# A change to a kernel

A Trainium2 kernel in raw Bass. Each change is traced through the code before it is run; then its result is given, and at the end why.

## The inputs

From the reference program:

~~~python
D_MODEL = 1024
BATCH = 1
SEQ = 256
DEPTH = 2
N_MIXERS = 2
N_A_LAYERS = (DEPTH + N_MIXERS - 1) // N_MIXERS
N_B_LAYERS = DEPTH // N_MIXERS
ATTN_HEAD_DIM = 128
ATTN_HEADS = D_MODEL // ATTN_HEAD_DIM
MOBA_BLOCK = 256
MOBA_TOPK = 3
Q_CHUNK = 128
ROPE_THETA = 10000.0
SSM_EXPAND = 2
SSM_D_INNER = SSM_EXPAND * D_MODEL
SSM_HEAD_DIM = 64
SSM_HEADS = SSM_D_INNER // SSM_HEAD_DIM
SSM_GROUPS = 8
SSM_HEADS_PER_GROUP = SSM_HEADS // SSM_GROUPS
SSM_STATE = 128
SSM_CONV = 4
SSM_CHUNK = 128
SSM_CONV_DIM = SSM_D_INNER + 2 * SSM_GROUPS * SSM_STATE
SSM_IN_DIM = SSM_D_INNER + SSM_CONV_DIM + SSM_HEADS
D_FF = 2816
EPS = 1e-6
DEPTH_2 = 1
HG_HEADS = 8
HG_DK = 128
HG_DV = D_MODEL // HG_HEADS
HG_CHUNK = 64
RET_HEADS = 8
RET_DV = D_MODEL // RET_HEADS
RET_DK = RET_DV // 2
RET_CHUNK = 128
ROPE_BASE = 10000.0
HG_Q = HG_HEADS * HG_DK
HG_V = HG_HEADS * HG_DV
RET_Q = RET_HEADS * RET_DK
RET_V = RET_HEADS * RET_DV
D_IN = sum(SPLITS)
_drawn_inputs = setup_inputs
def setup_inputs(seed=0):
    out = dict(first_inputs(seed))
    for name, value in second_inputs(seed + 1).items():
        if name != "x":
            out[name + "_2"] = value
    return out
def setup_inputs(seed=0):
    import zlib
    import numpy as np
    out = dict(_drawn_inputs(seed))
    spreads = {}
    factors = {'attn_q_norm': 4.641,
     'attn_k_norm': 5.414,
     'ssm_conv_b': 3.041,
     'norm_g_2': 6.492,
     'b_ada_2': 6.115,
     'hg_lb_logits_2': 8.0,
     'hg_norm_g_2': 8.0,
     'ret_norm_g_2': 8.0}
    for name, (base, spread) in spreads.items():
        noise = np.random.default_rng([zlib.crc32(name.encode()), seed]).standard_normal(out[name].shape)
        drawn = base * np.exp(spread * noise) if base else spread * noise
        out[name] = __import__('jax').numpy.asarray(drawn.astype(out[name].dtype))
    for name, factor in factors.items():
        out[name] = (out[name] * factor).astype(out[name].dtype)
    return out
~~~

## The kernel

This version passes the check below. Parts that the changes do not touch are left out, as marked.

~~~python
from contextlib import ExitStack
import numpy as np
import concourse.bass as bass
from concourse import mybir
F32 = mybir.dt.float32
R32 = mybir.dt.float32r
I32 = mybir.dt.int32
U32 = mybir.dt.uint32
ALU = mybir.AluOpType
ACT = mybir.ActivationFunctionType
X_AXIS = mybir.AxisListType.X
P = 128
SEQ = 256
TT = SEQ // P
D = 1024
KD = D // P
# ... lines 17 to 26 left out
GROUPS = 8
# ... lines 28 to 40 left out
SLOTS = 3
# ... lines 42 to 48 left out
ROUND = 1.5 * 2.0 ** 23
def first_constants():
    i = np.arange(P)
    ident = np.eye(P)
    causal = np.where(i[None, :] <= i[:, None], 0.0, MASKED)
    runsum = (i[:, None] <= i[None, :]) * 1.0
    freq = np.broadcast_to(10000.0 ** (-np.arange(HALF) / HALF), (P, HALF))
    head = i[:, None]
    group_of_head = (head // HPG == np.arange(GROUPS)) * 1.0
    head_in_group = (head % HPG == np.arange(HPG)) * 1.0
    return np.concatenate([ident, causal, causal.T, runsum, np.ones((P, P)), freq, group_of_head, head_in_group],
                          1).astype(np.float32)
FIRST = {"ident": (0, P), "causal": (P, P), "causal_t": (2 * P, P), "runsum": (3 * P, P), "ones": (4 * P, P),
         "freq": (5 * P, HALF), "group_of_head": (5 * P + HALF, GROUPS), "head_in_group": (5 * P + HALF + GROUPS, HPG)}
FIRST_W = 5 * P + HALF + GROUPS + HPG
def second_constants():
    i = np.arange(P)
    s, t = i[:, None], i[None, :]
    own = i[:, None] // HG_C * HG_C + np.arange(HG_C)[None, :]
    masks = [s == own]
    for level in range(1, LEVELS + 1):
        b, h = 2 ** level, 2 ** (level - 1)
        masks.append((s // b == own // b) & (s % b < h) & (own % b >= h))
    masks = np.concatenate([m * 1.0 for m in masks], 1)
    gamma = np.log(1.0 - 2.0 ** (-5.0 - np.arange(RH)))
    rel = t - s
    decay = np.concatenate([np.where(rel >= 0, np.exp(g * np.maximum(rel, 0)), 0.0) * RDK ** -0.5 for g in gamma], 1)
    xi = np.concatenate([np.exp(gamma[2 * j + (i[:, None] >= RDK)] * (t + 1.0)) for j in range(RH // 2)], 1)
    zeta = np.exp(gamma[None, :] * (P - 1.0 - i[:, None])) * RDK ** -0.5
    inv = 1.0 / (10000.0 ** np.linspace(0.0, 1.0, RHALF))
    ang = np.arange(SEQ)[:, None] * inv.astype(np.float32).astype(np.float64)[None, :]
    cos = np.cos(ang).reshape(TT, P, RHALF).transpose(1, 0, 2).reshape(P, TT * RHALF)
    sin = np.sin(ang).reshape(TT, P, RHALF).transpose(1, 0, 2).reshape(P, TT * RHALF)
    keep = np.broadcast_to((np.arange(SEQ) % HG_C != 0) * 1.0, (P, SEQ))
    return np.concatenate([masks, decay, xi, zeta, cos, sin, keep], 1).astype(np.float32)
SECOND, _at = {}, 0
for _name, _w in (("levels", (LEVELS + 1) * HG_C), ("decay", RH * P), ("xi", RH // 2 * P), ("zeta", RH),
                  ("cos", TT * RHALF), ("sin", TT * RHALF), ("keep", SEQ)):
    SECOND[_name] = (_at, _w)
    _at += _w
SECOND_W = _at
ROWS, _at = {}, 0
for _name, _n in (("ffn1_norm", 16), ("mix_norm", 16), ("ffn2_norm", 16), ("norm_g_2", 8), ("ssm_norm", 16),
                  ("ssm_conv_b", 32), ("c_2", 8), ("hg_lb_logits_2", 16)):
    ROWS[_name] = (_at, _n)
    _at += _n
assert _at == P
# ... lines 96 to 101 stand in the diff
    FIRST_UNIT[_name] = UNITS
    UNITS += _n
def place(unit, step=0, per=0):
    return unit + per * step, unit % SLOTS, unit // SLOTS + per // SLOTS * step
def build(nc, w, out):
    with ExitStack() as ctx:
        sems = {}
        def sem(name):
            if name not in sems:
                sems[name] = ctx.enter_context(nc.semaphore(name))
            return sems[name]
        counts = {}
        def in_order(engine, name):
            def order(*instructions):
                for i in instructions:
                    i.then_inc(sem(name), 1)
# ... lines 118 to 124 stand in the diff
            assert offset + size <= nc.sbuf_usable_end, (name, offset + size - nc.sbuf_usable_end)
            return t, offset + -(-size // 64) * 64
        def keep(name, shape, dt=F32):
            t, top[0] = at(top[0], name, shape, dt)
            return t
        def region(start):
            end = [start]
            def take(name, shape, dt=F32):
                t, end[0] = at(end[0], name, shape, dt)
                return t
            return take, end
        x = keep("x", [P, TT, D])
        hT = keep("hT", [P, KD, 2, SEQ], R32)
        hT_hi, hT_lo = hT[:, :, 0, :], hT[:, :, 1, :]
        raw = keep("raw", [P, SLOTS, UNIT])
        w_hi = keep("w_hi", [P, SLOTS, UNIT], R32)
        w_lo = keep("w_lo", [P, SLOTS, UNIT], R32)
        ffn_tiles = top[0]
        silu_g = keep("silu_g", [P, TT, FC])
        hid = keep("hid", [P, TT, FC])
        hidT_hi = keep("hidT_hi", [P, 2, SEQ], R32)
        hidT_lo = keep("hidT_lo", [P, 2, SEQ], R32)
        const1 = keep("const1", [P, FIRST_W])
        cols = keep("cols", [P, P])
        taps = keep("taps", [P, P])
        sumsq = keep("sumsq", [P, 2, TT])
        meansq = keep("meansq", [P, TT])
        rstd = keep("rstd", [P, TT])
        half_rstd_and_use = keep("half_rstd_and_use", [P, TT + 1])
        half_rstd, table_use = half_rstd_and_use[:, 0:TT], half_rstd_and_use[:, TT:TT + 1]
        neg_half = keep("neg_half", [P, 2 * SH])
        gate2 = keep("gate2", [P, D])
        mod_cols = keep("mod_cols", [P, 16])
        gain2 = keep("gain2", [P, KD])
# ... lines 159 to 165 stand in the diff
            return const1[:, a:a + n]
        ident, ones = c1("ident"), c1("ones")
        def col(name, n, count=1):
            a = ROWS[name][0] + n
            return cols[:, a:a + count]
        start, start_end = region(WORK + 8192)
        rows_in = start("rows_in", [P, P])
        taps_in = start("taps_in", [P, P])
        pos_i = start("pos_i", [P, TT], I32)
        pos_f = start("pos_f", [P, TT])
        angle = start("angle", [P, 2, TT, HALF])
        turns = start("turns", [P, 2, TT, HALF])
        trig = start("trig", [P, 2, TT, HALF])
        norm, _ = region(WORK)
        xn = norm("xn", [P, TT, D])
        ffn, _ = region(WORK + 7 * 8192)
        hidT = ffn("hidT", [P, 2, SEQ])
        hidT_parts = ((hidT_hi, hidT_lo), (ffn("odd_hidT_hi", [P, 2, SEQ], R32), ffn("odd_hidT_lo", [P, 2, SEQ], R32)))
        SEEN = (slice(0, P), slice(P, 3 * P))
        r, r_end = region(WORK)
        oT_hi = (r("oT_hi", [P, 4, SEQ], R32), hT_hi[:, 4:8, :])
        oT_lo = (r("oT_lo", [P, 4, SEQ], R32), hT_lo[:, 4:8, :])
        r, r_end = region(WORK + 8192)
        late_start = (nc.sbuf_usable_end - 6 * 1024) // 64 * 64
        rope_c = {}
        late, _ = region(late_start)
        for name in ("q", "k"):
            for part in ("cos", "sin"):
                rope_c[name, part] = late(f"{name}_{part}", [P, TT, 2, HALF])
        gains = late("qk_gains", [P, 2, HD])
        qk = r("qk", [P, TT, 2 * D])
        v_sb = r("v_sb", [P, TT, D])
        qk_sq = r("qk_sq", [P, TT, 512])
        qk_ss = r("qk_ss", [P, TT, 2 * HEADS])
        qk_ms = r("qk_ms", [P, TT, 2 * HEADS])
        qk_rstd = r("qk_rstd", [P, TT, 2 * HEADS])
        rope_a = r("rope_a", [P, TT, 4, HD])
        rope_b = r("rope_b", [P, TT, 4, HD])
        qkT = r("qkT", [P, 2, 2, SEQ])
        prob = r("prob", [P, 2, 3 * P])
        probT = r("probT", [P, 2, 3 * P])
        top_s = r("top_s", [P, HEADS, TT])
        bias_s = r("bias_s", [P, HEADS, TT])
        sum_s = r("sum_s", [P, HEADS, TT])
        inv_s = r("inv_s", [P, HEADS, TT])
        assert max(r_end[0], start_end[0]) <= late_start
        r, r_end = region(WORK)
        conv = r("conv", [P, 2, 4, SEQ])
        r, r_end = region(WORK)
# ... lines 215 to 240 left out
        r, r_end = region(WORK)
# ... lines 242 to 315 left out
        def split_lo(dve, unit, step=0, per=0):
            if unit >= UNITS:
                return
            n, slot, _ = place(unit, step, per)
            dve.wait_ge(sem("hi_ready"), n + 1)
            to, src, hi = w_lo[:, slot, :], raw[:, slot, :], w_hi[:, slot, :]
            if unit == FIRST_UNIT["ssm_dt"]:
                to = step_weights(w_hi, slot)[:, :, SH:2 * SH]
                src, hi = (step_weights(part, slot)[:, :, 0:SH] for part in (raw, w_hi))
            dve.tensor_tensor(to, src, hi.bitcast(F32), ALU.subtract).then_inc(sem("lo_ready"), 1)
# ... lines 326 to 343 left out
        def linear_unit(pe, unit, k0, tiles, a_hi, a_lo, banks, ready=None):
            hi, lo = use_unit(pe, unit)
            for kk in range(4):
                k = k0 + kk
                if ready:
                    pe.wait_ge(sem(ready[0] + "_hi"), ready[1] + k + 1)
                for t in range(TT):
                    a = a_hi[:, k, t * P:(t + 1) * P]
                    pe.matmul(psum[:, banks[t], :], a, hi[:, kk, :], start=k == 0, stop=False)
                    pe.matmul(psum[:, banks[t], :], a, lo[:, kk, :], start=False, stop=False)
            for kk in range(4):
                k = k0 + kk
                if ready:
                    pe.wait_ge(sem(ready[0]), ready[1] + k + 1)
                for t in range(TT):
                    m = pe.matmul(psum[:, banks[t], :], a_lo[:, k, t * P:(t + 1) * P], hi[:, kk, :], start=False,
                                  stop=k == tiles - 1)
            m.then_inc(sem("unit_used"), 1)
        def last_by_tokens(pe, unit, tiles, a_hi, a_lo, banks, first_done):
            hi, lo = use_unit(pe, unit)
            for t in range(TT):
                to = psum[:, banks[t], :]
                for kk in range(4):
                    k = tiles - 4 + kk
                    a, b = a_hi[:, k, t * P:(t + 1) * P], a_lo[:, k, t * P:(t + 1) * P]
                    pe.matmul(to, a, hi[:, kk, :], start=False, stop=False)
                    pe.matmul(to, a, lo[:, kk, :], start=False, stop=False)
                    m = pe.matmul(to, b, hi[:, kk, :], start=False, stop=kk == 3)
                m.then_inc(sem("unit_used" if t else first_done), 1)
        def turned_chunk(pe, unit, banks, ready=None, between=None):
            for j in range(2):
                hi, lo = use_unit(pe, unit + j)
                tiles = [(c, psum[:, banks[c // 2], (c % 2) * SEQ:(c % 2 + 1) * SEQ], slice(c * P, (c + 1) * P))
                         for c in range(4)]
                for kk in range(4):
                    k = 4 * j + kk
                    if ready:
                        pe.wait_ge(sem(ready[0] + "_hi"), ready[1] + k + 1)
                    for c, to, cs in tiles:
                        pe.matmul(to, hi[:, kk, cs], hT_hi[:, k, :], start=k == 0 and c % 2 == 0, stop=False,
                                  skip_group_check=True)
                        pe.matmul(to, lo[:, kk, cs], hT_hi[:, k, :], start=False, stop=False, skip_group_check=True)
                for kk in range(4):
                    k = 4 * j + kk
                    if ready:
                        pe.wait_ge(sem(ready[0]), ready[1] + k + 1)
                    for c, to, cs in tiles:
                        m = pe.matmul(to, hi[:, kk, cs], hT_lo[:, k, :], start=False, stop=k == KD - 1,
                                      skip_group_check=True)
                m.then_inc(sem("unit_used"), 1)
                if j == 0 and between:
                    between()
        def joint_banks(c):
            b = 4 * (c % 2)
            return (b, b + 1, b + 2, b + 3)
# ... lines 399 to 416 stand in the diff
            if len(banks) == 4:
                return banks[k // 2]
            return banks[k if k < 2 else k // 2 + 1]
        def turned_x(n, k):
            at_ = (k % 2) * SEQ if k >= 2 or n == 4 else 0
            return psum[:, turned_x_bank(n, k), at_:at_ + SEQ]
        def last_of_bank(n, k):
            return k if k < 2 and n != 4 else k | 1
        def squares(act, n, parts=((0, 0), (0, 1), (1, 0), (1, 1))):
            for h, t in parts:
                if n:
                    act.wait_ge(sem("x_added"), 4 * (n - 1) + (2 * t + h if n in BY_TILE else 2 * h + t) + 1)
                else:
                    act.wait_ge(sem("x_in"), 16 * TT)
                cs = slice(512 * h, 512 * (h + 1))
                act.activation(xn[:, t, cs], x[:, t, cs], ACT.Square, scale=D ** -0.5, accum_out=sumsq[:, h, t:t + 1])\
                   .then_inc(sem("sumsq"), 1)
        HALVES = (slice(0, D // 2), slice(D // 2, D))
        def norm_act(act, n, gain, deferred, late_unit=UNITS):
            if not deferred:
                squares(act, n, [(0, 0), (1, 0), (0, 1)])
                for t, cs in ((0, HALVES[0]), (0, HALVES[1]), (1, HALVES[1])):
                    act.wait_ge(sem("rstd"), rstd_count(n, t))
                    act.activation(xn[:, t, cs], x[:, t, cs], ACT.Copy, scale=rstd[:, t:t + 1]).then_inc(sem("xn_act"), 1)
            if gain:
                hT_hi_tiles(act, n, gain, range(KD))
            if deferred:
                squares(act, n)
            split_hi(act, late_unit)
        def hT_hi_tiles(act, n, gain, ks):
            for k in ks:
                act.wait_ge(sem("xT"), KD * n + last_of_bank(n, k) + 1)
                act.activation(hT_hi[:, k, :], turned_x(n, k), ACT.Copy, scale=col(gain[0], gain[1] + k))\
                   .then_inc(sem("hT_hi"), 1)
        def hT_lo_tiles(dve, n, gain, ks):
            for k in ks:
                dve.wait_ge(sem("hT_hi"), KD * n + last_of_bank(n, k) + 1)
                dve.scalar_tensor_tensor(hT_lo[:, k, :], turned_x(n, k), col(gain[0], gain[1] + k),
                                         hT_hi[:, k, :].bitcast(F32), ALU.mult, ALU.subtract).then_inc(sem("hT"), 1)
        BY_TILE = (4, 6)
        def rstd_count(n, t=0):
            return n + sum(m < n for m in BY_TILE) + t + 1
        def tokenwise_norm_pool(pool, n):
            order = in_order(pool, "gpsimd_order")
            done = 4 * n
            pool.wait_ge(sem("sumsq"), done + 1)
            order(pool.tensor_scalar(meansq[:, 0:1], sumsq[:, 0, 0:1], 1.0, EPS, ALU.mult, ALU.add))
            pool.wait_ge(sem("sumsq"), done + 2)
            order(pool.tensor_tensor(meansq[:, 0:1], meansq[:, 0:1], sumsq[:, 1, 0:1], ALU.add))
            pool.tensor_tensor(rstd[:, 0:1], meansq[:, 0:1], neg_half[:, 0:1], ALU.pow).then_inc(sem("rstd"), 1)
# ... lines 467 to 487 left out
        def norm_dve(dve, n, gain, deferred, units=()):
# ... lines 489 to 493 left out
            if gain:
                all_first = n in (2, 3, 5)
                hT_lo_tiles(dve, n, gain, range(KD if all_first else 4))
                for unit in early:
                    split_lo(dve, unit)
                if not all_first:
                    hT_lo_tiles(dve, n, gain, range(4, KD))
            for unit in late:
                split_lo(dve, unit)
# ... lines 503 to 538 left out
        def ffn_sp(sp, f, names, layer):
# ... lines 540 to 550 left out
            def first_unit():
                dst = raw_unit(0)
                for k in (0, 2):
                    for side, src in enumerate((gate, up)):
# ... lines 555 to 574 left out
        def ffn_pe(pe, f, n, before_last=None):
            done = NFC * FFNS.index(f)
            first, second_, loop, last = ffn_units(f)
            def gate_and_up(u, c, parity, step=0, per=0, ready=False):
                banks = pair_banks(parity)
                for j in range(2):
                    n_, slot, _ = place(u + j, step, per)
                    hi, lo = (part[:, slot, :].rearrange("p (k n) -> p k n", k=4) for part in (w_hi, w_lo))
                    if u + j:
                        pe.wait_ge(sem("hi_ready"), n_ + 1)
                    for kk in range(4):
# ... lines 586 to 588 left out
                        if ready:
                            pe.wait_ge(sem("hT_hi"), KD * n + k + 1)
                        for t in range(TT):
                            pe.matmul(psum[:, banks[t], :], hT_hi[:, k, t * P:(t + 1) * P], hi[:, kk, :],
                                      start=k == 0, stop=False)
                    for kk in range(4):
                        k = 4 * j + kk
                        if ready:
                            pe.wait_ge(sem("hT"), KD * n + k + 1)
                        for t in range(TT):
                            pe.matmul(psum[:, banks[t], :], hT_lo[:, k, t * P:(t + 1) * P], hi[:, kk, :],
                                      start=False, stop=False)
                    pe.wait_ge(sem("lo_ready"), n_ + 1)
                    for kk in range(4):
                        k = 4 * j + kk
                        for t in range(TT):
                            m = pe.matmul(psum[:, banks[t], :], hT_hi[:, k, t * P:(t + 1) * P], lo[:, kk, :],
# ... lines 606 to 609 left out
            def down(u, c, parity, step=0, per=0, start=False):
# ... lines 611 to 613 left out
                hi, lo = (part[:, slot, :].rearrange("p (k n) -> p k n", k=2) for part in (w_hi, w_lo))
                for k in range(2):
                    for t in range(TT):
                        a, b = (part[:, k, t * P:(t + 1) * P] for part in hidT_parts[parity])
                        for h in range(2):
                            to, cs = psum[:, 4 + 2 * t + h, :], slice(512 * h, 512 * h + 512)
                            pe.matmul(to, a, hi[:, k, cs], start=start and k == 0, stop=False)
                            pe.matmul(to, a, lo[:, k, cs], start=False, stop=False)
                            m = pe.matmul(to, b, hi[:, k, cs], start=False, stop=False)
                m.then_inc(sem("unit_used"), 1)
            def last_down(u, c):
                hi, lo = (part[:, u % SLOTS, :].rearrange("p (k n) -> p k n", k=2) for part in (w_hi, w_lo))
                pe.wait_ge(sem("lo_ready"), u + 1)
                pe.wait_ge(sem("ffn_hidT"), done + c + 1)
                for part, (t, h) in enumerate(last_parts(f)):
                    to, cs = psum[:, 4 + 2 * t + h, :], slice(512 * h, 512 * h + 512)
                    for k in range(2):
                        a, b = (both[:, k, t * P:(t + 1) * P] for both in hidT_parts[c % 2])
                        pe.matmul(to, a, hi[:, k, cs], start=False, stop=False)
                        pe.matmul(to, a, lo[:, k, cs], start=False, stop=False)
                        m = pe.matmul(to, b, hi[:, k, cs], start=False, stop=k == 1)
                    m.then_inc(sem("unit_used" if part == 3 else "down_part"), 1)
            gate_and_up(first, 0, 0, ready=True)
# ... lines 637 to 696 left out
        def ffn_dve(dve, f, before_last=None, ada=None):
# ... lines 698 to 713 left out
            def hidden_lo(c, parity):
                dve.wait_ge(sem("ffn_hidT_hi"), done + c + 1)
                hi, lo = hidT_parts[parity]
                dve.tensor_tensor(lo[:, :, :], hidT[:, :, :], hi[:, :, :].bitcast(F32), ALU.subtract)\
                   .then_inc(sem("ffn_hidT"), 1)
            split_lo(dve, first + SLOTS)
            times_gate(0, 0)
            turn(0)
            split_lo(dve, first + 1 + SLOTS)
            split_lo(dve, second_ + SLOTS)
            hidden_lo(0, 0)
            times_gate(1, 1)
            split_lo(dve, second_ + 1 + SLOTS)
            turn(1)
            def chunk(u, c, parity, step=0, per=0, pieces=()):
                split_lo(dve, u + SLOTS, step, per)
# ... lines 730 to 734 left out
                split_lo(dve, u + 1 + SLOTS, step, per)
                split_lo(dve, u + 2 + SLOTS, step, per)
# ... lines 737 to 744 left out
            split_lo(dve, last + SLOTS)
# ... lines 746 to 748 left out
            split_lo(dve, last + 1 + SLOTS)
            hidden_lo(TAIL, TAIL % 2)
            split_lo(dve, last + 2 + SLOTS)
# ... lines 752 to 754 left out
            for part, (t, h) in enumerate(last_parts(f)):
# ... lines 756 to 874 left out
        def start_dve(dve):
# ... lines 876 to 880 left out
            def first_lo(k):
# ... lines 882 to 886 left out
                part = dve.tensor_tensor(w_lo[:, 0, cs], raw[:, 0, cs], w_hi[:, 0, cs].bitcast(F32), ALU.subtract)
# ... lines 888 to 896 left out
            split_lo(dve, 1)
            hT_lo_tiles(dve, 0, ("ffn1_norm", 0), (6, 7))
            split_lo(dve, 2)
        def rope_tables_dve(dve):
            dve.wait_ge(sem("trig"), 1)
            sin, cos = trig[:, 0, :, :], trig[:, 1, :, :]
            for g, name in enumerate(("q", "k")):
# ... lines 904 to 952 left out
        def attn_sp(sp):
            u = FIRST_UNIT["qkv"]
            for c, n0 in enumerate(QKV_COLUMNS):
# ... lines 956 to 959 left out
        def load_by_rows(sp, stage, name):
            u = FIRST_UNIT[stage]
            for j, (k0, n) in enumerate(BY_ROWS):
                load_unit(sp, u + j, [(raw_unit((u + j) % SLOTS)[:, k:k + 2, :], src)
                                      for k, src in halves_of(name, k0, 512 * n)])
        def attn_pe(pe):
            norm_pe(pe, 1, True)
            u = FIRST_UNIT["qkv"]
            for c in range(6):
                if c >= 2:
                    pe.wait_ge(sem("qkv_copied"), TT * (c - 1))
                for j in range(2):
                    linear_unit(pe, u + 2 * c + j, 4 * j, KD, hT_hi, hT_lo, pair_banks(c),
                                ("hT", KD * 1) if c == 0 else None)
# ... lines 974 to 976 left out
            def wo_tile(j, k, ts=range(TT), high=True, low=True):
                n = BY_ROWS[j][1]
                pe.wait_ge(sem("lo_ready" if low else "hi_ready"), u + j + 1)
                hi, lo = (part[:, (u + j) % SLOTS, :].rearrange("p (k n) -> p k n", k=4) for part in (w_hi, w_lo))
                pe.wait_ge(sem("oT"), k + 1)
                for t in ts:
# ... lines 983 to 986 left out
                    if low:
                        pe.matmul(to, a, lo[:, k % 4, :], start=False, stop=False)
# ... lines 989 to 1121 left out
        def attn_dve(dve):
            u = FIRST_UNIT["qkv"]
            norm_dve(dve, 1, ("mix_norm", 0), True, second_and_third("qkv"))
            for i in range(12):
# ... lines 1126 to 1129 left out
                if i < 11:
                    split_lo(dve, u + i + SLOTS)
# ... lines 1132 to 1139 left out
            for slot in range(12 - FIRST_SLOT, HEAD_SLOTS):
                bias_dve(dve, slot)
                low_of_o(dve, slot)
                if slot == 12 - FIRST_SLOT:
                    split_lo(dve, last + SLOTS)
                prob_dve(dve, slot)
                if slot == 9:
                    split_lo(dve, u + SLOTS)
            split_lo(dve, u + 1 + SLOTS)
# ... lines 1149 to 1208 left out
        def add_to_x(dve, stage, units, banks):
            u = FIRST_UNIT[stage]
            for h in range(2):
                for j in range(units - 1):
                    split_lo(dve, u + units * h + j + SLOTS)
                dve.wait_ge(sem("unit_used"), u + units * (h + 1))
                add_half(dve, h, banks[h])
                if h == 0:
                    split_lo(dve, u + units - 1 + SLOTS)
        def add_half(dve, h, banks, ts=range(TT)):
            cs = slice(512 * h, 512 * h + 512)
            for t in ts:
                dve.tensor_tensor(x[:, t, cs], psum[:, banks[t], :], x[:, t, cs], ALU.add).then_inc(sem("x_added"), 1)
# ... lines 1222 to 1224 left out
        ITEMS = GROUPS * TT
# ... lines 1226 to 1236 left out
        def ssm_sp(sp):
# ... lines 1238 to 1243 left out
            load_linear(sp, "ssm_z", "ssm_w_in", 0, (0, 4), DI // 512)
            for i, (h, q) in enumerate(OUT_UNITS):
# ... lines 1246 to 1248 left out
        def ssm_pe(pe):
# ... lines 1250 to 1254 left out
            def step_sizes():
                use_unit(pe, FIRST_UNIT["ssm_dt"])
                slot = FIRST_UNIT["ssm_dt"] % SLOTS
                for k in range(KD):
                    m = pe.matmul(psum[:, 6, :], w_hi[:, slot, 2 * SH * k:2 * SH * k + P], hT[:, k, :, :], start=k == 0,
# ... lines 1260 to 1270 left out
            for c in range(CHUNKS):
# ... lines 1272 to 1278 left out
                turned_chunk(pe, xbc_unit(c), (b, b + 1), ("hT", KD * 4) if c == 0 else None,
# ... lines 1280 to 1292 left out
            def z_unit(j):
# ... lines 1294 to 1298 left out
                hi, lo = use_unit(pe, FIRST_UNIT["ssm_z"] + j)
                for kk in range(4):
                    k = k0 + kk
                    for t in range(TT):
                        a, b = hT_hi[:, k, t * P:(t + 1) * P], hT_lo[:, k, t * P:(t + 1) * P]
                        pe.matmul(psum[:, t, :], a, hi[:, kk, :], start=k == 0, stop=False)
                        pe.matmul(psum[:, t, :], a, lo[:, kk, :], start=False, stop=False)
# ... lines 1306 to 1316 left out
            def outputs(i):
# ... lines 1318 to 1323 left out
                for hh in range(HPG):
                    for n, (weights, rows) in enumerate(parts):
# ... lines 1326 to 1342 left out
            for j in range(ITEMS // 2):
# ... lines 1344 to 1355 left out
            for i, (h, q) in enumerate(OUT_UNITS[:-1]):
                linear_unit(pe, FIRST_UNIT["ssm_out"] + i, 4 * q, KI, yT_hi, yT_lo, OUT_BANKS[h], ("yT", 0))
                if i == 0:
                    outputs(ITEMS - 2)
                    outputs(ITEMS - 1)
                    turn_y(1)
                    pe.wait_ge(sem("y"), ITEMS)
# ... lines 1363 to 1373 left out
        def ssm_act(act):
# ... lines 1375 to 1378 left out
            def copy_z(q):
                act.wait_ge(sem("unit_used"), FIRST_UNIT["ssm_z"] + 2 * q + 2)
# ... lines 1381 to 1391 left out
            for c in range(CHUNKS):
# ... lines 1393 to 1424 left out
                    exps(1)
                split_hi(act, u + 1 + SLOTS)
                if 1 <= c <= X_CHUNKS:
                    copy_rows(c - 1)
                if c == CHUNKS - 1:
                    cross_exps(1)
                for i in range(4):
                    tile = 4 * c + i
                    if tile == 4 * CHUNKS - 2:
                        split_hi(act, FIRST_UNIT["ssm_z"] + SLOTS)
                        copy_z(0)
                    act.wait_ge(sem("conv_out"), tile + 1)
                    if i == 0 and 2 <= c < X_CHUNKS:
                        act.wait_ge(sem("rows_ready"), c - 1)
                    to = xT[:, c % 2, i, :] if c < X_CHUNKS else bcT[:, tile - 4 * X_CHUNKS, :]
                    act.activation(to, conv[:, c % 2, i, :], ACT.Silu, bias=col("ssm_conv_b", tile))\
                       .then_inc(sem("xbc"), 1)
            def group_squares(q):
                if q < 2:
                    act.wait_ge(sem("y_gated_early"), q + 1)
                else:
                    act.wait_ge(sem("y_gated"), q - 1)
                for t in range(TT):
                    for g in (2 * q, 2 * q + 1):
                        cs = slice(GW * g, GW * (g + 1))
                        act.activation(z[:, t, cs], y[:, t, cs], ACT.Square, accum_out=y_ss[:, t, g:g + 1])\
                           .then_inc(sem("y_ss"), 1)
            def group_scale(q):
                act.wait_ge(sem("y_rstd"), q + 1)
                for t in range(TT):
                    for g in (2 * q, 2 * q + 1):
                        cs = slice(GW * g, GW * (g + 1))
                        act.activation(y[:, t, cs], y[:, t, cs], ACT.Copy, scale=y_rstd[:, t, g:g + 1])\
                           .then_inc(sem("y_scaled"), 1)
            def silu_z(q):
                act.wait_ge(sem("z"), q + 1)
                zq = z[:, :, 512 * q:512 * (q + 1)]
                act.activation(zq, zq, ACT.Silu).then_inc(sem("z_silu"), 1)
            def turned_y(q):
                for k in range(4 * q, 4 * q + 4):
                    act.wait_ge(sem("y_turned"), (k | 1) + 1)
                    act.activation(yT_hi[:, k, :], y_bank(k), ACT.Copy, scale=col("ssm_norm", k))\
                       .then_inc(sem("yT_hi"), 1)
            for j in range(1, ITEMS // 2):
                if j in (3, 7):
                    copy_z(j // 2)
                exps(2 * j)
# ... lines 1472 to 1477 stand in the diff
                    act.wait_ge(sem("x_skip"), ITEMS // 2 - 1)
                    turned_y(0)
                if j == 4:
                    copy_z(2)
                split_hi(act, FIRST_UNIT["ssm_z"] + j + SLOTS)
                if j == 3:
                    silu_z(0)
# ... lines 1485 to 1492 stand in the diff
            u = FIRST_UNIT["ssm_out"] + SLOTS
            act.wait_ge(sem("x_skip"), ITEMS)
            turned_y(1)
            group_squares(2)
            split_hi(act, u)
            group_scale(2)
            group_squares(3)
            split_hi(act, u + 1)
            turned_y(2)
            group_scale(3)
            split_hi(act, u + 2)
            turned_y(3)
            for j in range(3, 7):
                split_hi(act, u + j)
        def y_bank(k):
            b = 2 + 2 * (k // 4 % 2) + k % 4 // 2
            return psum[:, b, (k % 2) * SEQ:(k % 2 + 1) * SEQ]
        def ssm_pool(pool):
            for name, src in (("dt_bias", "ssm_dt_bias"), ("a_rate", "ssm_a_log"), ("d_skip", "ssm_d")):
                pool.dma_start(per_head[name][:, :], w[src][0].partition_broadcast(P)).then_inc(sem("per_head_in"), 16)
            tokenwise_norm_pool(pool, 4)
            order = in_order(pool, "gpsimd_order")
            def load_cum(pair):
                hs = slice(2 * HPG * pair, 2 * HPG * (pair + 1))
                pool.dma_start((cum_early, cum_late)[pair % 2][:, :, :], cum_dram[hs, :].partition_broadcast(P))\
                    .then_inc(sem(f"cum_in_{pair % 2}"), 16)
            pool.wait_ge(sem("cum_stored"), 16)
            load_cum(0)
            pool.wait_ge(sem("rows"), X_CHUNKS)
            pool.wait_ge(sem("dt"), 1)
            def group_rstd(q):
                gs = slice(2 * q, 2 * q + 2)
                pool.wait_ge(sem("y_ss"), 4 * (q + 1))
                order(pool.tensor_scalar(y_ms[:, :, gs], y_ss[:, :, gs], 1.0 / GW, EPS, ALU.mult, ALU.add))
                pool.tensor_tensor(y_rstd[:, :, gs], y_ms[:, :, gs],
                                   neg_half[:, 0:4].rearrange("p (t g) -> p t g", t=TT), ALU.pow)\
                    .then_inc(sem("y_rstd"), 1)
            for i in range(ITEMS):
                g, t = divmod(i, TT)
                src = xs[:, t, g * GW:(g + 1) * GW].rearrange("p (h d) -> p h d", d=SP)
                hs = slice(HPG * g, HPG * (g + 1))
                if i >= 2:
                    pool.wait_ge(sem("ssm_out"), i - t)
                if i in (5, 9):
                    load_cum((i + 3) // 4)
                pool.tensor_tensor(xdt[:, i % 2, :, :], src, by_channel(per_token["dt"][:, t, hs]), ALU.mult)\
                    .then_inc(sem("xdt"), 1)
# ... lines 1540 to 1560 left out
        def ssm_dve(dve):
# ... lines 1562 to 1566 left out
            split_lo(dve, early)
            hT_lo_tiles(dve, 4, ("mix_norm", KD), range(4, KD))
            split_lo(dve, late)
# ... lines 1570 to 1595 left out
            for c in range(CHUNKS):
                u = xbc_unit(c)
                if c == DT_CHUNK:
                    split_lo(dve, FIRST_UNIT["ssm_dt"] + SLOTS)
                split_lo(dve, u + SLOTS)
# ... lines 1601 to 1635 left out
                    differences(1)
                for j in range(2):
                    if c == CHUNKS - 1 and j:
                        split_lo(dve, u + 1 + SLOTS)
                        weigh(0)
                        weigh(1)
                    dve.wait_ge(sem("conv_first"), 4 * c + 2 * j + 2)
                    for back in range(1, TAPS):
                        steps = []
                        for i in (2 * j, 2 * j + 1):
                            tap = (TAPS - 1 - back) * 32 + 4 * c + i
                            to = conv[:, c % 2, i, back:SEQ]
                            src = psum[:, 2 * (c % 2) + j, (i % 2) * SEQ:(i % 2 + 1) * SEQ - back]
                            steps.append(dve.scalar_tensor_tensor(to, src, taps[:, tap:tap + 1], to, ALU.mult, ALU.add))
                        if back < TAPS - 1:
                            order(*steps)
                        else:
                            for step in steps:
                                step.then_inc(sem("conv_out"), 1)
                if c < CHUNKS - 1:
                    split_lo(dve, u + 1 + SLOTS)
            y_order = in_order(dve, "vector_order")
            def lo_of_y(q):
                for k in range(4 * q, 4 * q + 4):
                    dve.wait_ge(sem("yT_hi"), (k | 1) + 1)
                    dve.scalar_tensor_tensor(yT_lo[:, k, :], y_bank(k), col("ssm_norm", k),
                                             yT_hi[:, k, :].bitcast(F32), ALU.mult, ALU.subtract)\
                       .then_inc(sem("yT"), 1)
            def finish(i):
                g, t = divmod(i, TT)
                dve.wait_ge(sem("ssm_out"), i + 1)
                dve.wait_ge(sem("x_skip"), i + 1)
                to = y[:, t, g * GW:(g + 1) * GW].rearrange("p (h d) -> p h d", d=SP)
                dve.tensor_tensor(to, psum[:, 6 + i % 2, 0:GW].rearrange("p (h d) -> p h d", d=SP),
                                  x_skip[:, i % 2, :, :], ALU.add).then_inc(sem("y"), 1)
            def gate_y(q):
                cs = slice(512 * q, 512 * (q + 1))
                dve.wait_ge(sem("y"), 4 * (q + 1))
                dve.wait_ge(sem("z_silu"), q + 1)
                dve.tensor_tensor(y[:, :, cs], y[:, :, cs], z[:, :, cs], ALU.mult).then_inc(sem("y_gated"), 1)
            for j in range(1, ITEMS // 2):
                differences(2 * j)
                differences(2 * j + 1)
                split_lo(dve, FIRST_UNIT["ssm_z"] + j - 1 + SLOTS)
                finish(2 * j - 2)
                finish(2 * j - 1)
                weigh(2 * j)
# ... lines 1683 to 1691 stand in the diff
            u = FIRST_UNIT["ssm_out"]
            for q in (2, 3):
                split_lo(dve, u + q - 2 + SLOTS)
                lo_of_y(q)
            for j in range(2, 6):
                split_lo(dve, u + j + SLOTS)
            dve.wait_ge(sem("unit_used"), u + 6)
            add_half(dve, 0, OUT_BANKS[0])
            split_lo(dve, u + 6 + SLOTS)
            for t in range(TT):
                if t:
                    dve.wait_ge(sem("unit_used"), u + 8)
                else:
                    dve.wait_ge(sem("out_part"), 2)
                add_half(dve, 1, OUT_BANKS[1], (t,))
        TURNED = [0, 512, 1024, 1536]
        HG_I, HG_Z, RQ, RV, RZ, GA, GB = 2048, 3072, 4096, 5120, 6144, 7168, 8192
        CHUNKS2 = TURNED + [HG_I, HG_I + 512, RQ, RQ + 512, RV, RV + 512, HG_Z, HG_Z + 512, GA, GA + 512,
                            RZ, RZ + 512, GB, GB + 512]
        NT = len(TURNED)
        TICKS = 2 * (len(CHUNKS2) - NT)
        STEPS = 2 * (LEVELS + 1)
        LAST_PIECES, LAST_BANKS = 2, (3, 4)
        LAST = [(0, 0, 512), (1, 0, 512), (0, 512, 512)] + [(1, 512 + 512 // LAST_PIECES * i, 512 // LAST_PIECES)
                                                            for i in range(LAST_PIECES)]
        JOIN, OUT_A = STEPS + 3, STEPS + 4
        RET_TURN, RET_SCORES, RET_STATE, OUT_B = range(STEPS + 7, STEPS + 11)
        def second_sp(sp):
            u = FIRST_UNIT["in2"]
            for c, n0 in enumerate(CHUNKS2):
                for j in range(2):
                    n = u + 2 * c + j
                    load_unit(sp, n, [(raw_unit(n % SLOTS)[:, k:k + 2, :], src)
                                      for k, src in halves_of("w_in_2", 4 * j, n0)])
            load_by_rows(sp, "out2", "w_out_2")
            sp.wait_ge(sem("final_0"), 2)
            sp.dma_start(out[0, 0:P, :], xn[:, 0, :]).then_inc(sem("stored"), 16)
            sp.wait_ge(sem("final_1"), 1)
            sp.dma_start(out[0, P:SEQ, D // 2:D], xn[:, 1, D // 2:D]).then_inc(sem("stored"), 16)
            sp.wait_ge(sem("stored"), 16 * (TT + 1))
        def second_pe(pe):
            keep_busy(pe, BUSY_BEFORE_XN)
            norm_pe(pe, 6, False)
            u = FIRST_UNIT["in2"]
            def turn_m(half):
                pe.wait_ge(sem("m"), half + 1)
                for k in range(4 * half, 4 * half + 4):
# ... lines 1739 to 1742 left out
            for c in range(NT):
                if c >= 2:
                    pe.wait_ge(sem("in2_out"), c - 1)
                joint_chunk(pe, u + 2 * c, joint_banks(c), ("hT", KD * 6) if c == 0 else None)
            for i in range(TICKS):
# ... lines 1748 to 1750 left out
                hi, lo = use_unit(pe, u + 2 * NT + i)
                for kk in range(4):
# ... lines 1753 to 1755 left out
                    for t in range(TT):
                        to = psum[:, pair_banks(c)[t], :]
                        a, b = hT_hi[:, k, t * P:(t + 1) * P], hT_lo[:, k, t * P:(t + 1) * P]
                        pe.matmul(to, a, hi[:, kk, :], start=k == 0, stop=False)
                        pe.matmul(to, a, lo[:, kk, :], start=False, stop=False)
# ... lines 1761 to 1774 left out
        def first_rows_of_out2(pe, unit, n, turn_m):
            hi, lo = use_unit(pe, unit)
            for k in range(4):
                pe.wait_ge(sem("mT_hi"), k + 1)
                for t in range(TT):
                    a = mT_hi[:, k, t * P:(t + 1) * P]
                    for bank, cs in out2_pieces(n, t):
                        to = psum[:, bank, 0:cs.stop - cs.start]
                        pe.matmul(to, a, hi[:, k, cs], start=k == 0, stop=False)
                        pe.matmul(to, a, lo[:, k, cs], start=False, stop=False)
# ... lines 1785 to 1793 left out
        def last_rows_of_out2(pe, unit, n):
            hi, lo = use_unit(pe, unit)
            pe.wait_ge(sem("mT"), KD)
            for t in range(TT):
                for bank, cs in out2_pieces(n, t):
                    to = psum[:, bank, 0:cs.stop - cs.start]
                    for kk in range(4):
                        a, b = (part[:, 4 + kk, t * P:(t + 1) * P] for part in (mT_hi, mT_lo))
                        pe.matmul(to, a, hi[:, kk, cs], start=False, stop=False)
                        pe.matmul(to, a, lo[:, kk, cs], start=False, stop=False)
# ... lines 1804 to 1812 left out
        def second_pe_tick(pe, i):
# ... lines 1814 to 1883 left out
            if i == OUT_B:
                pe.wait_ge(sem("ret_state"), 1)
                pe.wait_ge(sem("ret_q_cross"), 1)
                for t in range(TT):
                    for h in range(RH):
                        bank = psum[:, 4 + 2 * t + h % 2, h // 2 * P:(h // 2 + 1) * P]
                        m = pe.matmul(bank, ret_att[:, h * TT + t, :], ret_v[:, t, h * P:(h + 1) * P],
                                      start=h < 2, stop=t == 0, skip_group_check=True)
                    for h in range(RH if t else 0):
                        rows = slice(h % 2 * RDK, (h % 2 + 1) * RDK)
                        bank = psum[:, 4 + 2 * t + h % 2, h // 2 * P:(h // 2 + 1) * P]
                        m = pe.matmul(bank, ret_q_cross[rows, h // 2, :], ret_state[rows, h // 2, :],
                                      start=False, stop=True, skip_group_check=True)
# ... lines 1897 to 1907 left out
        def second_act(act):
# ... lines 1909 to 1914 left out
            def hi_of_h(k):
                act.wait_ge(sem("h_act"), 2 * (k // 4) + k % 2 + 1)
                act.activation(hT_hi[:, k, :], h_tmp[:, k, :], ACT.Copy).then_inc(sem("hT_hi"), 1)
            def hi_at_once(k):
                act.wait_ge(sem("xT"), 6 * KD + last_of_bank(6, k) + 1)
                act.activation(hT_hi[:, k, :], turned_x(6, k), ACT.Identity, bias=mod_cols[:, k:k + 1],
                               scale=gain2[:, k:k + 1]).then_inc(sem("hT_hi"), 1)
# ... lines 1922 to 2040 left out
        def second_pool(pool):
            tokenwise_norm_pool(pool, 6)
            pool.wait_ge(sem("hT"), 7 * KD)
# ... lines 2044 to 2120 left out
        def second_dve(dve):
# ... lines 2122 to 2126 left out
            for n, l in enumerate((l0, l1)):
                dve.tensor_tensor(lb_e[:, n, :], l, lb_top[:, :], ALU.subtract).then_inc(sem("lb_parts"), 1)
            norm_dve(dve, 6, None, False)
            def modulated(k):
                dve.wait_ge(sem("hT_hi"), 6 * KD + last_of_bank(6, k) + 1)
                dve.tensor_scalar(h_tmp[:, k, :], turned_x(6, k), gain2[:, k:k + 1], mod_cols[:, k:k + 1],
                                  ALU.mult, ALU.add).then_inc(sem("h_dve"), 1)
            for k in range(KD):
                if k % 4 < 2:
                    modulated(k)
                if k == 4:
                    split_lo(dve, early)
                second_dve_lo(dve, k)
            split_lo(dve, late)
# ... lines 2141 to 2146 left out
            for c in range(NT):
                split_lo(dve, u + 2 * c + SLOTS)
                dve.wait_ge(sem("in2_low"), c + 1)
                dve.tensor_tensor(joint_out(c), joint_half(c, 0), joint_out(c), ALU.add).then_inc(sem("in2_sum"), 1)
                split_lo(dve, u + 2 * c + 1 + SLOTS)
# ... lines 2152 to 2168 left out
            for i in range(TICKS):
# ... lines 2170 to 2176 left out
                split_lo(dve, u + 2 * NT + i + SLOTS)
# ... lines 2178 to 2183 left out
            split_lo(dve, FIRST_UNIT["out2"] + SLOTS)
            for n, (t, a, width) in enumerate(LAST):
# ... lines 2186 to 2218 left out
        def second_dve_lo(dve, k):
            if k % 4 >= 2:
                dve.wait_ge(sem("hT_hi"), 6 * KD + k + 1)
            else:
                dve.wait_ge(sem("h_dve"), 2 * (k // 4) + k % 2 + 1)
            dve.tensor_tensor(hT_lo[:, k, :], h_tmp[:, k, :], hT_hi[:, k, :].bitcast(F32), ALU.subtract)\
               .then_inc(sem("hT"), 1)
# ... lines 2226 to 2402 left out
~~~

## The check

Each version is built for the chip and then run in the instruction-level simulator with its race detector on. The run must end, and the outputs must be finite and agree with the reference within bounds. A version can fail by a data race, a semaphore race, a deadlock, NaN or inf, wrong values, a read of memory that it has not written, or a refusal by the build. The simulator fills memory that was never written with NaN and refuses most reads of bytes that still belong to an earlier tile.

## Change 1, to the kernel above

~~~diff
--- before.py
+++ after.py
@@ -96,6 +96,7 @@
 STAGES = [("ffn1_0", 3 * NFC), ("qkv", 12), ("wo", 4), ("ffn2_0", 3 * NFC), ("ffn1_1", 3 * NFC), ("ssm_xbc", 10),
           ("ssm_dt", 1), ("ssm_xbc_last", 6), ("ssm_z", 8), ("ssm_out", 8), ("ffn2_1", 3 * NFC), ("in2", 36),
           ("out2", 4)]
+LINE = 512
 FFNS = ("ffn1_0", "ffn2_0", "ffn1_1", "ffn2_1")
 FIRST_UNIT, UNITS = {}, 0
 for _name, _n in STAGES:
@@ -118,7 +119,7 @@
                 counts[name] = counts.get(name, 0) + len(instructions)
                 engine.wait_ge(sem(name), counts[name])
             return order
-        top = [-(-nc.sbuf_base // 64) * 64]
+        top = [-(-nc.sbuf_base // LINE) * LINE]
         def at(offset, name, shape, dt=F32):
             t = nc.alloc_sbuf_tensor_at(name, shape, dt, offset=offset)
             size = int(np.prod(shape[1:])) * 4
@@ -159,7 +160,7 @@
         silu_c = keep("silu_c", [P, KD])
         last_ms = keep("last_ms", [P, 4])
         ones_r = keep("ones_r", [P, P], R32)
-        WORK = -(-top[0] // 128) * 128
+        WORK = -(-top[0] // LINE) * LINE
         psum = ctx.enter_context(nc.psum_tensor("psum", [P, 8, 512], F32))
         def c1(name):
             a, n = FIRST[name]
@@ -399,18 +400,33 @@
         def joint_chunk(pe, unit, banks, ready=None):
             for j in range(2):
                 hi, lo = use_unit(pe, unit + j)
+                apart = ready and j == 0
                 for kk in range(4):
                     k = 4 * j + kk
                     if ready:
+                        pe.wait_ge(sem(ready[0] + "_hi" if apart else ready[0]), ready[1] + k + 1)
+                    for c, b in enumerate(banks):
+                        cs = slice(c * P, (c + 1) * P)
+                        if apart:
+                            pe.matmul(psum[:, b, 0:SEQ], hi[:, kk, cs], hT_hi[:, k, :], start=k == 0, stop=False,
+                                      skip_group_check=True)
+                            pe.matmul(psum[:, b, 0:SEQ], lo[:, kk, cs], hT_hi[:, k, :], start=False, stop=False,
+                                      skip_group_check=True)
+                        else:
+                            pe.matmul(psum[:, b, :].rearrange("p (s n) -> p s n", s=2), hi[:, kk, cs],
+                                      hT[:, k, :, :], start=k == 0, stop=False, skip_group_check=True)
+                for kk in range(4):
+                    k = 4 * j + kk
+                    if apart:
                         pe.wait_ge(sem(ready[0]), ready[1] + k + 1)
                     for c, b in enumerate(banks):
-                        pe.matmul(psum[:, b, :].rearrange("p (s n) -> p s n", s=2), hi[:, kk, c * P:(c + 1) * P],
-                                  hT[:, k, :, :], start=k == 0, stop=False, skip_group_check=True)
-                for kk in range(4):
-                    k = 4 * j + kk
-                    for c, b in enumerate(banks):
-                        m = pe.matmul(psum[:, b, 0:SEQ], lo[:, kk, c * P:(c + 1) * P], hT_hi[:, k, :], start=False,
-                                      stop=k == KD - 1, skip_group_check=True)
+                        cs = slice(c * P, (c + 1) * P)
+                        if apart:
+                            m = pe.matmul(psum[:, b, SEQ:2 * SEQ], hi[:, kk, cs], hT_lo[:, k, :], start=False,
+                                          stop=False, skip_group_check=True)
+                        else:
+                            m = pe.matmul(psum[:, b, 0:SEQ], lo[:, kk, cs], hT_hi[:, k, :], start=False,
+                                          stop=k == KD - 1, skip_group_check=True)
                 m.then_inc(sem("unit_used"), 1)
         def turned_x_bank(n, k):
             banks = {0: (2, 3, 4, 6, 7), 2: (4, 5, 6, 7, 2), 4: (4, 5, 6, 7), 5: (2, 3, 4, 5, 6), 6: (2, 5, 4, 6, 7)}.get(n, (2, 3, 4, 6, 5))
@@ -1472,6 +1488,8 @@
                 exps(2 * j + 1)
                 if j == 5:
                     group_squares(0)
+                if j == 7:
+                    group_squares(1)
                 if j < 7:
                     cross_exps(j + 1)
                 if j == 6:
@@ -1485,8 +1503,6 @@
                     silu_z(1)
                 if j == 5:
                     group_scale(0)
-                if j == 6:
-                    group_squares(1)
             group_scale(1)
             silu_z(2)
             silu_z(3)
@@ -1683,9 +1699,9 @@
                 weigh(2 * j + 1)
                 if j == 6:
                     lo_of_y(0)
-            split_lo(dve, FIRST_UNIT["ssm_z"] + ITEMS // 2 - 1 + SLOTS)
             finish(ITEMS - 2)
             finish(ITEMS - 1)
+            split_lo(dve, FIRST_UNIT["ssm_z"] + ITEMS // 2 - 1 + SLOTS)
             gate_y(2)
             lo_of_y(1)
             gate_y(3)
~~~

### Trace

1. The hunks in order.
   - `LINE = 512` is new.
   - `top` starts at a multiple of 512 instead of 64.
   - `WORK` is rounded to 512 instead of 128.
   - `joint_chunk` gets `apart = ready and j == 0`. This touches PSUM banks `banks`, operands `hT_hi`, `hT_lo`, `hT`, `hi`, `lo`, and semaphores `hT_hi`, `hT`, `unit_used`.
   - ACT's `group_squares(1)` moves from the end of trip j=6 to trip j=7 after `exps(15)`. This touches `y`, `z`, `y_ss` and the wait on `y_gated_early`.
   - DVE's `split_lo` of unit `ssm_z + 7 + SLOTS` moves behind `finish(14)` and `finish(15)`. This touches `w_lo` and `lo_ready`.

2. Alignment. Every kept tensor shifts by less than 512 bytes, and `WORK` by less than about 1 KiB in all. `late_start` hangs from `nc.sbuf_usable_end` and stays put. The asserts `offset + size <= nc.sbuf_usable_end` and `max(r_end[0], start_end[0]) <= late_start` watch the limits. The full total needs left-out lines, so it cannot be formed. All starts remain multiples of 64, so fp32 alignment holds.

3. `joint_chunk` with `ready` None, which is c = 1, 2, 3 in `second_pe`. `apart` is None, no wait is emitted, and the first loop issues the 512-column matmuls. The second loop issues the `lo` matmuls on `0:SEQ` with `stop=k == KD - 1`. That is the old sequence.

4. `joint_chunk` with c=0, `ready = ("hT", 48)`, j=0: do the accumulation bits come out right? At k=0, bank b gets `start=True` on columns 0:256. The PSUM page of the Trainium skill says such a write clears the bits of the whole 2 KiB bank over the written quadrants.
   - `lo` then adds to columns 0:256, and k=1..3 add.
   - Columns 256:512 have clear bits. The first matmul `hi x hT_lo[:, 0]` with `start=False` overwrites them, and k=1..3 add.
   - At j=1, k=4..7 add over all 512 columns, then `lo` adds on 0:256.

   Each half gets its own sum: the left `(hi+lo) x hT_hi`, the right `hi x hT_lo`. The values agree with the old order apart from rounding. The increment hangs on the last matmul m, one per unit, as before.

5. Semaphore values. The precedence is `(ready[0] + "_hi") if apart else ready[0]`, so the PE waits for `hT_hi` >= 49 at k=0, 52 at k=3. Is `hT_hi` counted in k order? `second_dve_lo(2)` waits for 51 before using k=2, and `modulated(4)` waits for 48 + 5 + 1 = 54. Both fit increments in order of k. The `hT_lo` reads wait for `hT` >= 49..52. For j=1 the joint read waits for `hT` >= 53..56, and DVE writes `hT_lo[k]` only after it has seen the matching high part. The SBUF operands are covered.

6. The destination banks need the same question: who used banks 0..3 last? `joint_banks(0)` has b = 0, so the banks are (0, 1, 2, 3). For n=6 `turned_x_bank` has (2, 5, 4, 6, 7):
   - k=0 lives in bank 2 and k=1 in bank 5;
   - k=2,3 live in bank 4, k=4,5 in bank 6, k=6,7 in bank 7.

   So bank 2 holds the turned activations of k=0, in columns 0:256, and is also the third bank of joint chunk 0.

7. Readers of bank 2. ACT's `hi_at_once(k)` reads `turned_x(6, k)` and increments `hT_hi`. Once `hT_hi` = 49, that read for k=0 is complete. DVE has its own read:
   `dve.wait_ge(sem("hT_hi"), 6 * KD + last_of_bank(6, k) + 1)` followed by `dve.tensor_scalar(h_tmp[:, k, :], turned_x(6, k), ...)`.
   For k=0, `last_of_bank(6, 0)` is 0, so DVE starts this read at `hT_hi` >= 49, exactly the value that now releases the PE.

8. The old order: the PE waited for `hT` >= 49. That increment comes from `second_dve_lo(0)`, which waits for `h_dve` >= 1, which is posted by `modulated(0)` when its bank 2 read is complete. The chain read, `h_dve`, `hT`, PE write was closed. In the new code the PE waits on `hT` only in the second loop, after it has already issued k=0..3 into all four banks.

9. First trip in the new code: wait `hT_hi` >= 49; bank 0 `hi`, `lo`; bank 1 `hi`, `lo`; bank 2 `hi` with `start=True` on columns 0:256. Is there another wait that might cover the DVE read? `use_unit(pe, u)` stands before it, and its body is left out. If it waits for `lo_ready` of unit u, that is DVE's split of the first in2 unit. The splits printed inside this norm are `early`, at k == 4, and `late`; their assignment is left out. The helper used for qkv is called `second_and_third`, and `ffn_dve` runs on to `split_lo(dve, last + 2 + SLOTS)` before this stage, so the first unit is split ahead of `modulated(0)`. Such a wait does not order the PE behind the read.

10. The consequence. DVE reads bank 2, columns 0:256, while the PE may write the same bytes on all partitions. Four short matmuls on banks 0 and 1 precede the write, but elapsed time is not an order. The PSUM page gives a PE write and a VectorE read of one bank and quadrant at once as `PSUM_COLLISION`, and asks for a semaphore guard by bank. Even with no overlap in time, if the write came first `h_tmp[:, 0, :]` would be made of products. No semaphore separates the two accesses.

11. Banks 0, 1 and 3 hold no turned tile for n=6. Their previous users lie before the norm and keep whatever waits they had. The k=1 tile in bank 5 is not touched by chunk 0.

12. `group_squares(1)` at j=7. It still follows `group_squares(0)` and precedes `group_scale(1)`, so the `y_ss` counts keep their order. The earlier `copy_z(3)` writes another column block of `z`. Whether `exps(14)` depends on Pool work that waits for `y_ss` >= 8 lies in left-out lines.

13. Moved `split_lo`: its unit is ssm_z+10, which is ssm_out+2. `finish(14)` waits for `ssm_out` >= 15, from PE's `outputs(14)`, run after the linear unit ssm_out+0. DVE's loop at j=7 has already split ssm_z+9 = ssm_out+1, and `lo_of_y(0)` ran at j=6. The PE needs ssm_out+2 only after those outputs, so no cycle appears.

14. Weighing. Arithmetic, SBUF waits and the moved split hold on the printed lines. The fault is the PE's early write to bank 2 against `modulated(0)`, both released by `hT_hi` >= 49 with nothing between them. The race detector should report it before wrong values can be compared.

Verdict before the run: it fails with a data race (chance of passing: 5 in 100).

### Result

The version failed with a data race.

~~~text
PsumBankConflict: PSUM bank conflict (core 0): PE WRITE(psum) and the earlier DVE READ(psum) both use PSUM bank 2, partitions 0-31, and nothing orders them: the earlier instruction is DVE instruction #1429 and engine PE is only synchronized with DVE instructions through #1428.
Prior Instruction I-4733 : DVE TensorScalarPtr wait:S[hT_hi]>=49 out=[dt.float32@h_tmp_141_set:[[2048, 128], [1, 256]]] in=[dt.float32@psum_set+1024:[[4096, 128], [1, 256]], dt.float32@gain2_68_set:[[8, 128], [1, 1]], dt.float32@mod_cols_67_set:[[16, 128], [1, 1]]] op0=AluOpType.mult reverse0=False op1=AluOpType.add reverse1=False apply_transpose=False is_tensor_scalar_addr=False is_scalar_tensor_tensor=False is_tensor_tensor_scan=False negate_second_output=False  update:S[h_dve]++1
Current Instruction I-9970 :  PE Matmult out=[dt.float32@psum_set+1024:[[4096, 128], [1, 256]]] in=[dt.float32r@hT_50_set:[[4096, 128], [1, 256]], dt.float32r@w_hi_52_set+2304:[[6144, 128], [1, 128]]] start_tensor_calc=True stop_tensor_calc=False tile_size=(128, 128) tile_position=(0, 0) 
~~~

## Trying a fix

Step 10 of the trace found it: PE write I-9970 at psum+1024 is chunk 0's c=2, k=0 matmul in bank 2. DVE read I-4733, instruction #1429, is modulated(0), and both are released by hT_hi >= 49. The write must wait for h_dve >= 1.

~~~diff
--- before.py
+++ after.py
@@ -409,4 +409,6 @@
                         cs = slice(c * P, (c + 1) * P)
                         if apart:
+                            if k == 0 and b == turned_x_bank(6, 0):
+                                pe.wait_ge(sem("h_dve"), 1)
                             pe.matmul(psum[:, b, 0:SEQ], hi[:, kk, cs], hT_hi[:, k, :], start=k == 0, stop=False,
                                       skip_group_check=True)
~~~

The first h_dve increment is posted by modulated(0) itself, so every PE write to bank 2 follows that read. It needs no product of chunk 0, hence no cycle. The message has PE synchronized through DVE #1428, which covers earlier DVE users of bank 3 too. Banks 4 to 7 are reused only after hT reaches 56. What remains is a fault in left-out lines or a value bound. Chance of passing: 90 in 100.

The patched version passed the check.

The run confirms that waiting for `h_dve` >= 1 removes the reported conflict and that no other fault shows in this check; the patched version was not run on a chip. The patch cures the fault. It holds chunk 0's first bank 2 product, and the PE work queued behind it, until `modulated(0)` is complete; the four products on banks 0 and 1 before it stay free. "every PE write to bank 2 follows that read" holds for chunk 0 onward; the turned tile was put there by an earlier PE write.

## Why change 1 failed

The rule is in the message and in the PSUM page of the Trainium skill: a TensorE write and a VectorE read of one bank and quadrant need a semaphore between them. Before the change the wait for `hT` supplied it, through `second_dve_lo(0)` and `h_dve`. A chip could be harmed too, depending on timing: by `PSUM_COLLISION` and wrong data, or by products read as activations (not run).

The trace in hindsight. The verdict before the run was right. Step 9 decided it, with the bank map of step 6 and the closed chain of step 8. Step 9 rested on left-out lines for the body of `use_unit`; the message settles that doubt, since no wait there synchronized PE with the read. Step 12 left the `exps(14)` dependence open, and step 2 the space total. The patched version keeps both changes, so its pass settles them for this check, and step 13's reading without a cycle stands there too. The trace named no second fault, and the patched version showed none.

To carry over. When a consumer's wait is moved from a late semaphore to an earlier one, list every read and write that the late one implied was finished, including other engines' accesses to the PSUM banks that the consumer overwrites, not only the operands it reads.
